# A change to a kernel

A Trainium2 kernel in Tile. Each change is traced through the code before it is run; then its result is given, and at the end why.

## The reference

~~~python
import numpy as np
def setup_inputs():
    B, N = 8, 2176
    return {
        "a": np.random.randn(B, N, N).astype(np.float32),
        "b": np.random.randn(B, N, N).astype(np.float32),
    }
def reference(a, b):
    prod = np.matmul(a, b)
    traces = np.diagonal(prod, axis1=1, axis2=2).sum(axis=-1)
    return traces.astype(np.float32)
import numpy as _np_drawn
_drawn = setup_inputs
def setup_inputs():
    _np_drawn.random.seed(228853995)
    return _drawn()
~~~

## The kernel

This version passes the check below.

~~~python
from contextlib import ExitStack
import concourse.bass as bass
import concourse.tile as tile
from concourse import mybir
from concourse._compat import with_exitstack
class Counted:
    def __init__(self, nc, name):
        self.sem, self.count = nc.alloc_semaphore(name), 0
    def by(self, ins, n=1):
        ins.then_inc(self.sem, n)
        self.count += n
        return self.count
@with_exitstack
def kernel_body(
    ctx: ExitStack,
    tc: tile.TileContext,
    a: bass.AP,
    b: bass.AP,
    out: bass.AP,
):
    nc = tc.nc
    P = 128
    BATCH, N, N2 = a.shape
    assert N == N2 and N % P == 0
    NT = N // P
    SIX, FIVE = 6, 5
    TWICE = 2 * SIX
    assert TWICE + FIVE == NT
    LAST = BATCH - 1
    bf16 = mybir.dt.bfloat16
    f32 = mybir.dt.float32
    MUL, ADD = mybir.AluOpType.mult, mybir.AluOpType.add
    SLOTS = 3
    HALF = 8 * P
    const = ctx.enter_context(tc.tile_pool(name="const", bufs=1))
    big = ctx.enter_context(tc.tile_pool(name="big", bufs=1))
    psum = ctx.enter_context(tc.tile_pool(name="psum", bufs=1, space=bass.MemoryType.PSUM))
    at = big.tile([P, NT, N], bf16, tag="at")
    a_six = big.tile([P, TWICE, N], bf16, tag="a_six")
    b_six = big.tile([P, TWICE, N], bf16, tag="b_six")
    five = big.tile([P, FIVE, N], bf16, tag="five")
    identity32 = const.tile([P, P], f32, tag="identity32")
    identity16 = const.tile([P, P], bf16, tag="identity16")
    ones = const.tile([P, 1], f32, tag="ones")
    sums = const.tile([P, 2 * LAST], f32, tag="sums")
    late = const.tile([P, 8], f32, tag="late")
    diagonal = const.tile([P, P], bf16, tag="diagonal")
    result = const.tile([P, BATCH], f32, tag="result")
    slots = [psum.tile([P, 8, P], f32, tag=f"aT{k}", name=f"aT{k}") for k in range(SLOTS)]
    trace_ps = psum.tile([P, P], f32, tag="trace")
    total = psum.tile([1, 2 * LAST + 1], f32, tag="total")
    groups = [(0, SIX), (SIX * P, SIX), (TWICE * P, FIVE)]
    def tiles_of(rows, start, m):
        words = rows.bitcast(f32)
        dst = at[:, :, start:start + P * m].rearrange("q v (p r) -> q v p r", r=m)
        pairs, singles = [], []
        for first, bm in groups:
            v = first // P
            if bm % 2 == 0:
                for t in range(bm // 2):
                    pairs.append((v + 2 * t, first // 2 + t, bm // 2))
            else:
                singles += [(v + r, first + r, bm) for r in range(bm)]
        for v, c0, step in pairs:
            yield (
                [(f32, r, words[:, r, c0:c0 + step * (P - 1) + 1:step]) for r in range(m)],
                dst[:, v:v + 2, :, :],
                lambda ps: ps[:, 0:m, :].bitcast(bf16).rearrange("q r (p s) -> q s p r", s=2),
            )
        each = 16 // m
        for at0 in range(0, len(singles), each):
            some = singles[at0:at0 + each]
            yield (
                [
                    (bf16, n * m + r, rows[:, r, c0:c0 + step * (P - 1) + 1:step])
                    for n, (_, c0, step) in enumerate(some) for r in range(m)
                ],
                dst[:, some[0][0]:some[0][0] + len(some), :, :],
                lambda ps, k=len(some): ps.bitcast(bf16).rearrange("q a b -> q (a b)")[
                    :, 0:k * m * P
                ].rearrange("q (n r p) -> q n p r", r=m, p=P),
            )
    six_tiles = [
        t for g in range(2)
        for t in tiles_of(a_six[:, g * SIX:(g + 1) * SIX, :], g * SIX * P, SIX)
    ]
    five_tiles = list(tiles_of(five, TWICE * P, FIVE))
    tiles = six_tiles + five_tiles
    EACH, HEAD = len(tiles), len(six_tiles)
    on_vector = [n for n in range(EACH) if n % 4 == 3]
    on_scalar = [n for n in range(EACH) if n % 4 != 3]
    def flat(t):
        return t.rearrange("p r k -> p (r k)")
    def six(src):
        return src[0:TWICE * P, :].rearrange("(g p r) k -> p g (r k)", g=2, r=SIX)
    def rows_of(src, start, m, r0, r1):
        return src[start:start + P * m, :].rearrange("(p r) k -> p (r k)", r=m)[:, r0 * N:r1 * N]
    by_twos = "p (g r) k -> p g (r k)"
    def last_b(v):
        if v < TWICE:
            return b_six[:, v, :]
        return five[:, v - TWICE, :]
    class Piece:
        def __init__(self, v0, v1, lo=0, hi=N):
            self.v0, self.v1, self.lo, self.hi = v0, v1, lo, hi
            t, base = (b_six, 0) if v0 < TWICE else (five, TWICE)
            start, m = next((s, m) for s, m in groups if s <= v0 * P < s + m * P)
            r0, r1 = v0 - start // P, v1 - start // P
            assert r1 <= m and (v1 - v0 == 1 or (lo, hi) == (0, N))
            self.dst = flat(t[:, v0 - base:v1 - base, :])[:, lo:hi + (v1 - v0 - 1) * N]
            src = b[LAST, start:start + P * m, :].rearrange("(p r) k -> p (r k)", r=m)
            self.src = src[:, r0 * N + lo:(r1 - 1) * N + hi]
    pieces = [
        Piece(0, 6), Piece(6, 10), Piece(10, 12), Piece(12, 14), Piece(14, 15), Piece(15, 16),
        Piece(16, 17, 6 * P, N), Piece(16, 17, 2 * P, 6 * P), Piece(16, 17, 0, 2 * P),
    ]
    shares = [
        (0, N, 0), (0, N, 0), (0, 0, 7), (0, 0, 6), (0, N, 0), (HALF, N, 2),
        (6 * P, 11 * P, 0), (0, 0, 0), (0, 0, 0),
    ]
    with tc.tile_critical(no_gpsimd_drain=True):
        def counted(name):
            return Counted(nc, name)
        first_row, first_five = counted("first_row"), counted("first_five")
        d_a6, d_a5, d_b6, d_b5 = (counted(f"load_{x}") for x in ("a6", "a5", "b6", "b5"))
        d_late = [counted(f"late{n}") for n in range(len(pieces))]
        zeros, ready, cast = counted("zeros"), counted("ready"), counted("cast")
        moved, made = nc.alloc_semaphore("moved"), nc.alloc_semaphore("made")
        free = [nc.alloc_semaphore(f"free{k}") for k in range(SLOTS)]
        scalar_done, vector_done = counted("scalar_done"), counted("vector_done")
        product, early, added = counted("product"), counted("early"), counted("added")
        parts, summed, resulted = counted("parts"), counted("summed"), counted("resulted")
        stored, issued = counted("stored"), counted("issued")
        sp = nc.sync
        words = flat(b_six[:, 0:2, :].bitcast(f32))
        first_row.by(sp.dma_start(out=words, in_=rows_of(a[0], 0, SIX, 0, 1)), 16)
        for n in range(BATCH):
            if n == 0:
                sp.wait_ge(cast.sem, 2)
                sp.wait_ge(first_five.sem, 16)
            for load in (d_a6, d_a5):
                sp.wait_ge(load.sem, 16 * (n + 1))
                sp.sem_inc(moved)
        gp = nc.gpsimd
        def fetch(count, dst, src):
            count.by(gp.dma_start(out=dst, in_=src), 16)
        for n in range(BATCH):
            if n == 0:
                fetch(first_five, flat(a_six[:, 1:SIX, :]), rows_of(a[0], 0, SIX, 1, SIX))
                fetch(d_a6, flat(a_six[:, SIX:, :]), rows_of(a[0], SIX * P, SIX, 0, SIX))
                gp.wait_ge(zeros.sem, 2)
                for t in (identity32, identity16):
                    ready.by(gp.affine_select(
                        out=t, in_=t, compare_op=mybir.AluOpType.not_equal, fill=1.0, base=0,
                        pattern=[[-1, P]], channel_multiplier=1,
                    ))
            else:
                gp.wait_ge(made, EACH * (n - 1) + HEAD)
                fetch(d_a6, a_six.rearrange(by_twos, g=2), six(a[n]))
                gp.wait_ge(product.sem, 2 * n)
            fetch(d_a5, flat(five), rows_of(a[n], TWICE * P, FIVE, 0, FIVE))
            if n == 0:
                gp.wait_ge(cast.sem, 2)
            else:
                gp.wait_ge(product.sem, 2 * n - 1)
            if n < LAST:
                fetch(d_b6, b_six.rearrange(by_twos, g=2), six(b[n]))
                gp.wait_ge(made, EACH * (n + 1))
                fetch(d_b5, flat(five), rows_of(b[n], TWICE * P, FIVE, 0, FIVE))
                continue
            for k, piece in enumerate(pieces):
                if piece.v0 == TWICE:
                    gp.wait_ge(made, EACH * (n + 1))
                fetch(d_late[k], piece.dst, piece.src)
        gp.drain()
        pe = nc.tensor
        pe.wait_ge(ready.sem, 3)
        for k in range(SLOTS):
            pe.sem_inc(free[k])
        with pe.Fori(0, BATCH):
            for n, (moves, _, _) in enumerate(tiles):
                if n in (0, HEAD):
                    pe.wait_ge(moved, 1).then_inc(moved, -1)
                ps = slots[n % SLOTS]
                pe.wait_ge(free[n % SLOTS], 1).then_inc(free[n % SLOTS], -1)
                for dtype, place, src in moves:
                    if dtype == f32:
                        last = pe.transpose(ps[:, place, :], src, identity32)
                    else:
                        ps16 = ps.bitcast(bf16).rearrange("q a b -> q (a b)")
                        last = pe.transpose(ps16[:, place * P:(place + 1) * P], src, identity16)
                last.then_inc(made, 1)
        pe.wait_ge(product.sem, 2 * LAST)
        early.by(pe.matmul(total[:, 0:2 * LAST], ones, sums, start=True, stop=True))
        pe.wait_ge(scalar_done.sem, BATCH)
        pe.wait_ge(vector_done.sem, BATCH)
        work = []
        for k, (piece, (lo, hi, more)) in enumerate(zip(pieces, shares)):
            mine = []
            for v in range(piece.v0, piece.v1):
                row = last_b(v)
                for c in range(piece.lo, piece.hi, P):
                    if not lo <= c < hi:
                        mine.append((k, at[:, v, c:c + P], row[:, c:c + P]))
            work += mine
            if more:
                x = at[:, piece.v1 - 1, :]
                work += [(k, x[:, 0:P], x[:, 0:4 * P])] * more
        waited, real = -1, [w for w in work if w[2].shape[-1] == P]
        for w in work:
            k, x, y = w
            if k != waited:
                pe.wait_ge(d_late[k].sem, 16)
                waited = k
            if y.shape[-1] == P:
                ins = pe.matmul(trace_ps, x, y, start=w is real[0], stop=w is real[-1])
            else:
                pe.matmul(slots[0][:, 0:4, :], x, y, start=True, stop=True)
        added.by(ins)
        middle = N // 2
        act = nc.scalar
        act.wait_ge(first_row.sem, 16)
        cast.by(act.copy(out=a_six[:, 0, :middle], in_=words[:, :middle]))
        for n in range(BATCH):
            for t in on_scalar:
                _, dst, view = tiles[t]
                if t == on_scalar[0] and n:
                    act.wait_ge(product.sem, 2 * n)
                act.wait_ge(made, EACH * n + t + 1)
                ins = act.copy(out=dst, in_=view(slots[t % SLOTS]))
                if t != on_scalar[-1]:
                    ins.then_inc(free[t % SLOTS], 1)
                else:
                    scalar_done.by(ins)
        dve = nc.vector
        ready.by(dve.memset(ones, 1.0))
        for t in (identity32, identity16):
            zeros.by(dve.memset(t, 0.0))
        dve.wait_ge(first_row.sem, 16)
        cast.by(dve.tensor_copy(out=a_six[:, 0, middle:], in_=words[:, middle:]))
        def multiply_reduce(x, y, acc, out=None):
            return dve.tensor_tensor_reduce(
                out=x if out is None else out, in0=x, in1=y, scale=1.0, scalar=0.0,
                op0=MUL, op1=ADD, accum_out=acc,
            )
        for n in range(BATCH):
            for t in on_vector:
                _, dst, view = tiles[t]
                if t == on_vector[0] and n:
                    dve.wait_ge(product.sem, 2 * n)
                dve.wait_ge(made, EACH * n + t + 1)
                ins = dve.tensor_copy(out=dst, in_=view(slots[t % SLOTS]))
                if t != on_vector[-1]:
                    ins.then_inc(free[t % SLOTS], 1)
                else:
                    vector_done.by(ins)
            dve.wait_ge(vector_done.sem, n + 1).then_inc(free[on_vector[-1] % SLOTS], 1)
            dve.wait_ge(scalar_done.sem, n + 1).then_inc(free[on_scalar[-1] % SLOTS], 1)
            if n == LAST:
                continue
            for k, (load, t, v0) in enumerate(((d_b6, b_six, 0), (d_b5, five, TWICE))):
                dve.wait_ge(load.sem, 16 * (n + 1))
                product.by(multiply_reduce(
                    flat(at[:, v0:v0 + t.shape[1], :]), flat(t), sums[:, 2 * n + k:2 * n + k + 1],
                ))
        dve.wait_ge(early.sem, 1)
        dve.reduce_sum(
            out=result[:1, 0:LAST],
            in_=total[:, 0:2 * LAST].rearrange("o (b n) -> o b n", n=2),
            axis=mybir.AxisListType.X,
        )
        cols = 0
        for k, (piece, (lo, hi, _)) in enumerate(zip(pieces, shares)):
            if hi > lo:
                dve.wait_ge(d_late[k].sem, 16)
                t, base = (b_six, 0) if piece.v0 < TWICE else (five, TWICE)
                if piece.v1 - piece.v0 > 1:
                    x = flat(at[:, piece.v0:piece.v1, :])
                    y = flat(t[:, piece.v0 - base:piece.v1 - base, :])
                else:
                    x, y = at[:, piece.v0, lo:hi], last_b(piece.v0)[:, lo:hi]
                parts.by(multiply_reduce(x, y, late[:, cols:cols + 1]))
                cols += 1
        dve.wait_ge(added.sem, 1)
        parts.by(multiply_reduce(identity32, trace_ps, late[:, cols:cols + 1], out=diagonal))
        cols += 1
        for c in range(cols):
            pe.wait_ge(parts.sem, c + 1)
            ins = pe.matmul(
                total[:, 2 * LAST:], ones, late[:, c:c + 1], start=c == 0, stop=c == cols - 1,
            )
        summed.by(ins)
        dve.wait_ge(summed.sem, 1)
        resulted.by(dve.tensor_copy(out=result[:1, LAST:], in_=total[:, 2 * LAST:]))
        sp.wait_ge(resulted.sem, 1)
        stored.by(sp.dma_start(
            out=out.rearrange("(a b) -> a b", a=1), in_=result[:1, :],
        ), 16)
        sp.wait_ge(stored.sem, 16)
_INS = ['a', 'b']
_OUTS = [((8,), 'float32')]
def kernel(**inputs):
    import numpy as _np
    import concourse.bacc as _bacc
    import concourse.tile as _tile
    from concourse import mybir as _mybir
    from concourse.bass_utils import run_bass_kernel_spmd as _run
    nc = _bacc.Bacc("TRN2", target_bir_lowering=False, num_devices=1)
    arrays, args = {}, []
    for name in _INS:
        a = _np.ascontiguousarray(inputs[name])
        if a.dtype.kind in "iu":
            a = a.astype(_np.int64)
        arrays[f"in_{name}_dram"] = a
        args.append(nc.dram_tensor(f"in_{name}_dram", a.shape, _mybir.dt.from_np(a.dtype), kind="ExternalInput").ap())
    for i, (shape, dtype) in enumerate(_OUTS):
        dt = _mybir.dt.from_np(_np.dtype(dtype))
        args.append(nc.dram_tensor(f"out_{i}_dram", shape, dt, kind="ExternalOutput").ap())
    with _tile.TileContext(nc) as tc:
        kernel_body(tc, *args)
    r = _run(nc, [arrays], core_ids=[0])
    got = tuple(r.results[0][f"out_{i}_dram"] for i in range(len(_OUTS)))
    return got[0]
~~~

## The check

Each version is built for the chip and then run in the instruction-level simulator with its race detector on. The run must end, and the outputs must be finite and agree with the reference within bounds. A version can fail by a data race, a semaphore race, a deadlock, NaN or inf, wrong values, a read of memory that it has not written, or a refusal by the build. The simulator fills memory that was never written with NaN and refuses most reads of bytes that still belong to an earlier tile. Tile gives a tile its slot at its first write; tiles of one tag take their slots in the order in which the code first writes them, while other ready work may be reordered; a deadlock over slots is found when the kernel is built.

## Change 1, to the kernel above

~~~diff
--- before.py
+++ after.py
@@ -118,7 +118,7 @@
         (0, N, 0), (0, N, 0), (0, 0, 7), (0, 0, 6), (0, N, 0), (HALF, N, 2),
         (6 * P, 11 * P, 0), (0, 0, 0), (0, 0, 0),
     ]
-    with tc.tile_critical(no_gpsimd_drain=True):
+    with tc.tile_critical(no_gpsimd_drain=True) as section:
         def counted(name):
             return Counted(nc, name)
         first_row, first_five = counted("first_row"), counted("first_five")
@@ -296,7 +296,9 @@
         stored.by(sp.dma_start(
             out=out.rearrange("(a b) -> a b", a=1), in_=result[:1, :],
         ), 16)
-        sp.wait_ge(stored.sem, 16)
+    with tc.issue_after(section):
+        landed = gp.to_reg(16)
+        gp.wait_ge(stored.sem, landed)
 _INS = ['a', 'b']
 _OUTS = [((8,), 'float32')]
 def kernel(**inputs):
~~~

### Trace

1. Hunks in order.
   - Hunk one turns `with tc.tile_critical(no_gpsimd_drain=True):` into the same call bound `as section`. No buffer, bank or shape changes.
   - Hunk two removes `sp.wait_ge(stored.sem, 16)`, the last SP instruction. After the critical section it adds a `tc.issue_after(section)` block with `landed = gp.to_reg(16)` and `gp.wait_ge(stored.sem, landed)`. It touches semaphore `stored` and one Pool register.

2. Names. `gp = nc.gpsimd` and `stored = counted("stored")` are bound inside the `with` body. A Python `with` opens no scope, so both are still bound in `kernel_body` afterwards. The semaphore comes from `nc.alloc_semaphore(name)`, which is not a context manager, so no printed line returns it at the end of the block.

3. Count on `stored`. The only increment is `stored.by(sp.dma_start(...), 16)`, issued once. The value goes from 0 to 16, and `landed` holds 16. The Trainium skill's DMA engine page says that only the full 16 means all data has landed, and that intermediate values say nothing. The threshold is the full count and no other increment can meet it, so no semaphore race arises here.

4. What did the removed wait protect? It held SP until the 8 floats of `result[:1, :]` had reached `out`. `result` has bufs=1 and is the only tile of its tag. Nothing after the section writes it or `out`, so no reuse can overtake the store. What is needed is that some engine sees the store land before the kernel ends, and the Pool wait supplies that if it executes after the store is issued.

5. Could Pool reach the wait before it issues its loads? If it did, Pool would stop at `stored` = 0. `fetch(first_five, ...)` would never run, SP's `sp.wait_ge(first_five.sem, 16)` would hang, and the store would never be issued. The order of section and wait on Pool therefore decides.
   - In code order Pool runs n=0 with `first_five`, `d_a6`, `d_a5`, `d_b6`, `d_b5`; a middle trip such as n=3 waits on `made` and `product` and then fetches; n=7 fetches the nine pieces. Then come `gp.drain()`, the register move and the wait.
   - The critical section is a discrete unit, traced first. All its tiles get their first write inside it, so nothing earlier holds it back. The scheduler's heap goes by priority, and the two later instructions come behind it.
   - `issue_after` adds an edge only on the engine of `section`, and a section on several engines may get none. The edge may thus be absent; trace priority still places the section first.

6. Does Pool being held at the end block another engine? After `gp.drain()` Pool has no work that others need: the final SP wait is `sp.wait_ge(resulted.sem, 1)`, raised by VectorE. VectorE waits on `summed` from TensorE, and TensorE on `parts`. None of these needs Pool after its last `fetch`. SP issues the store, its 16 increments arrive and Pool continues. If the end of the section joins the engines, SP has by then issued the store without waiting, and Pool still meets 16 later.

7. Operand form. `to_reg(16)` writes a Pool register and the wait reads it on the same engine, in code order. The wait compares with a register in place of an immediate. No printed line shows the builder's rule on a register operand here, nor on a hand-written wait outside a critical section. The Trainium skill does not say. No space is used in SBUF or PSUM.

8. What does `section` hold? No printed line shows what the context manager yields. If it yields something without an engine, `issue_after` would fail while building. This is the largest open point, and it cannot be settled from the text.

9. The compute data path is untouched: `result[:1, 0:LAST]` and `result[:1, LAST:]` are both written by VectorE, the second with `resulted`, before the store. Values stay as before.

10. Weighing. No race, value or memory fault was found. The riskiest new access is the Pool wait on `stored`. It is closed by the critical unit traced ahead of it and by `stored.by(..., 16)`, the sole increment. What remains is a refusal at build over `section` or the wait, then a hang if the wait were placed ahead of the section. The forecast is a pass, with moderate confidence.

Verdict before the run: it passes the check (chance of passing: 57 in 100).

### Result

The version deadlocked.

~~~text
DeadlockException: Deadlock detected!
simulate(): machine quiescent with 23 timeline(s) still parked — deadlock:
  core 0 I-1047: parked on SemWait { wait: SyncWait { sync_type: semaphore, id: 131, ant_name: Some("stored"), wait_mode: sem_ge_reg, wait_value: None, wait_reg: Some("Pool_val_16_1045") }, receive_overhead_ns: 8 }
  core 0 I-196: parked on SemWait { wait: SyncWait { sync_type: semaphore, id: 116, ant_name: Some("ready"), wait_mode: sem_ge_imm, wait_value: Some(3), wait_reg: None }, receive_overhead_ns: 12 }
  core 0 I-537: parked on SemWait { wait: SyncWait { sync_type: semaphore, id: 119, ant_name: Some("made"), wait_mode: sem_ge_imm, wait_value: Some(1), wait_reg: None }, receive_overhead_ns: 8 }
[cut]
~~~

## Trying a fix

The message parks I-1047 on `stored` with `wait_reg` `Pool_val_16_1045`: it is the Pool wait that the change placed after the section. I-196, TensorE's wait for `ready` at 3, gets only one increment from the `ones` memset; the other two are Pool's `affine_select` calls. Pool therefore stands at the wait before them. The only increment of `stored` is SP's last DMA, which needs Pool's loads, so the cycle closes. I-537 waits for `made` at 1, which TensorE raises later. The rest of the list is cut. The line `with tc.issue_after(section):` set this off: left outside the section, the wait was not held behind Pool's work. A repair must supply that order. Keeping both Pool lines in the section does so without relying on an edge to what `section` holds.

~~~diff
--- before.py
+++ after.py
@@ -297,5 +297,4 @@
             out=out.rearrange("(a b) -> a b", a=1), in_=result[:1, :],
         ), 16)
-    with tc.issue_after(section):
         landed = gp.to_reg(16)
         gp.wait_ge(stored.sem, landed)
~~~

Both Pool lines now belong to the critical section and follow the fetches and `gp.drain()` in Pool's order. SP issues the store without needing Pool again, its single increment brings `stored` to 16, and the wait ends. The threshold still comes from a register and SP keeps no final wait. The remaining risks are a refusal of `to_reg` inside the section and a complaint about the store at the section's end; neither looks likely. Chance of passing: 88 in 100.

The patched version passed the check.

The run confirms that with both Pool lines in the section nothing parks; it was not run on a chip. The patch cures the fault: Pool reaches the wait after its fetches and `gp.drain()`, and the wait on Pool with its register threshold stays. It gives up `tc.issue_after(section)` and the place outside the section, so `as section` is left unused. The move of `to_reg` was not tested alone.

## Why change 1 failed

The rule comes from Tile: instructions with no dependency may be reordered, and `issue_after` adds its edge only from what its block traces on the engine of the instruction it is given; no printed line shows that for `section` this engine was Pool. The wait reads no tile, so no data dependency stood in for one. Before the change the wait followed the store in SP's own order inside the section. What `section` carries is not printed, so why the edge was missing stays open.

The program was built, and the Trainium skill's architecture page describes the engines as having their own instruction streams, synchronised by semaphores. A chip would likely hang as well (not run).

The trace in hindsight. Step 5 went wrong. It asked the right question and even recorded that the edge of `issue_after` "may thus be absent", then closed with "trace priority still places the section first". Trace order is no dependency, and priority ranks only what is ready; step 5's "nothing earlier holds it back" holds for the wait as well, which needs only its register. The check was to look for an edge from the section to `gp.wait_ge(stored.sem, landed)`: the wait touches no tile, and the section uses `nc.sync`, `nc.gpsimd`, `nc.tensor`, `nc.scalar` and `nc.vector`, so nothing printed showed that the helper would add an edge on Pool.

Step 6 describes only a Pool that reaches the wait after `gp.drain()`, as it does in the patched version. Step 10's "It is closed by the critical unit traced ahead of it" falls with step 5, although step 10 did keep the hang as a lesser possibility. Step 8's fear of a refusal did not come true, since the failing version was built. Step 7's register operand was accepted, as `sem_ge_reg` in the message shows. Step 3's count, 0 to 16, is right.

To carry over. When a semaphore wait whose count is in a register is moved out of a multi-engine critical section in Tile, find the explicit edge that keeps it behind the section on its engine; neither source order nor `issue_after` on such a section is proof of one.
